# A change to a kernel

A Trainium2 kernel in Tile for eight cores. Each change is traced through the code before it is run; then its result is given, and at the end why.

## The inputs

From the reference program:

~~~python
D_MODEL = 1024
BATCH = 1
SEQ = 1024
DEPTH = 2
N_HEADS_A = 8
HEAD_DIM_A = 64
KV_LATENT = 256
IDX_HEADS = 8
IDX_DIM = 64
TOPK_MAX = 256
Q_BLOCK = 128
SSM_D_INNER = 1024
SSM_HEADS = 16
SSM_HEAD_DIM = SSM_D_INNER // SSM_HEADS
SSM_GROUPS = 2
SSM_STATE = 128
SSM_CONV = 4
SSM_CHUNK = 128
SC_WIDTH = D_MODEL
SC_CONV = 3
D_FF = -(-8 * D_MODEL // (3 * 256)) * 256
EPS = 1e-6
A_SIZES = (N_HEADS_A * HEAD_DIM_A, KV_LATENT, IDX_HEADS * IDX_DIM, IDX_DIM, IDX_HEADS)
B_SIZES = (SSM_D_INNER, SSM_D_INNER + 2 * SSM_GROUPS * SSM_STATE, SSM_HEADS)
D_IN_EVEN = sum(A_SIZES) + sum(B_SIZES)
D_OUT_EVEN = N_HEADS_A * HEAD_DIM_A + SSM_D_INNER
kernel_name = "hybrid_dsa_ssd_shortconv_trunk"
~~~

The reference program's inputs, by name, type and shape, before any split over the cores:

~~~text
x: bfloat16 [1, 1024, 1024]
l0_attn_norm: bfloat16 [1024]
l0_in_w: bfloat16 [1024, 3928]
l0_kv_norm: bfloat16 [256]
l0_w_uk: bfloat16 [8, 64, 256]
l0_w_uv: bfloat16 [8, 256, 64]
l0_conv_w: bfloat16 [4, 1536]
l0_conv_b: bfloat16 [1536]
l0_dt_bias: bfloat16 [16]
l0_A_log: bfloat16 [16]
l0_D: bfloat16 [16]
l0_ssm_norm: bfloat16 [1024]
l0_out_w: bfloat16 [1536, 1024]
l0_ffn_norm: bfloat16 [1024]
l0_w_gate: bfloat16 [1024, 2816]
l0_w_up: bfloat16 [1024, 2816]
l0_w_down: bfloat16 [2816, 1024]
l1_conv_norm: bfloat16 [1024]
l1_in_w: bfloat16 [1024, 3072]
l1_conv_w: bfloat16 [3, 1024]
l1_out_w: bfloat16 [1024, 1024]
l1_ffn_norm: bfloat16 [1024]
l1_w_gate: bfloat16 [1024, 2816]
l1_w_up: bfloat16 [1024, 2816]
l1_w_down: bfloat16 [2816, 1024]
final_norm: bfloat16 [1024]
~~~

## The kernel

This version passes the check below. Parts that the changes do not touch are left out, as marked.

~~~python
import numpy as np
import concourse.bass as bass
import concourse.tile as tile
from concourse import mybir
from concourse.kernels.custom_comms.operand import DstId, remote_transfer
from concourse.libnrt import PhysicalAddress, get_dma_mask_from_physical, logical_to_physical_core_id
dt = mybir.dt
A = mybir.AluOpType
F = mybir.ActivationFunctionType
X = mybir.AxisListType
RG = [list(range(8))]
P = 128
SHARD = ("core_a", "core_b", "hbm")
NBIS = 10
BIG = 1.0e30
# ... lines 16 to 24 left out
def _tables():
    t = np.arange(1024, dtype=np.float32)
    bias = np.where(t[None, :] <= t[:, None], -1e-12 * t[None, :], -1e20).astype(np.float32)
    bias = bias.reshape(8, 128, 1024)
# ... lines 29 to 33 left out
    rows = np.zeros((1024, 40), np.float32)
    rows[:, 0] = 1.0 / n
    rows[:, 1] = 0.25 * np.where(small, 0.5, al / (al + be))
    rows[:, 2] = 0.25 * np.where(small, 0.5, 1.0 / (al + be))
    rows[:, 3] = np.where(small, 0.0, 1.0)
    rows[:, 4] = np.where(small, -1e19, 0.0)
    for c in range(8):
        sl = slice(c * 128, c * 128 + 128)
        for j in range(8):
            rows[sl, 8 + j] = 1.0 if j < c else 0.0
            rows[sl, 16 + j] = 0.0 if j < c else -BIG
            rows[sl, 24 + j] = 1.0 if j == c - 1 else 0.0
            rows[sl, 32 + j] = 1.0 if j == c - 2 else 0.0
    rows = rows.reshape(8, 128, 40)
# ... lines 48 to 50 left out
    return bias, rows, U, ident, maskT
def bc(ap, shape):
    return ap.to_broadcast(shape)
def kernel(tc, ins, outs):
    nc = tc.nc
    ins = {k: v[tuple(slice(None) for _ in v.shape)] for k, v in ins.items()}
    f32, f16, b16 = dt.float32, dt.float16, dt.bfloat16
    V, S, T, G, SY = nc.vector, nc.scalar, nc.tensor, nc.gpsimd, nc.sync
    pid = SY.partition_id()
    par = pid % 2
    parv = V.partition_id() % 2
# ... lines 62 to 64 left out
    with tc.sbuf_pool(name="const", bufs=1) as cp, \
            tc.sbuf_pool(name="wts", bufs=7) as wp, \
            tc.psum_pool(name="psa", bufs=4) as pa:
        pbc = tc.psum_pool(name="psb", bufs=2)
        pb = pbc.__enter__()
        early = tc.sbuf_pool(name="main", bufs=1)
        mp = early.__enter__()
        xb = cp.tile([P, 1024], b16, name="xb")
        xr = cp.tile([P, 1024], f32, name="xr")
        vr = cp.tile([92, P], b16, name="vr")
        sg_t = cp.tile([1, 8], f32, name="sg_t")
        def psa(dtype=f32, shape=(P, 512)):
            return pa.tile(list(shape), dtype, name="a", tag="a")
# ... lines 78 to 83 left out
        def flat(ap):
            return ap.rearrange("p a b -> p (a b)")
        def rstd(src, n, out_r):
            ss = mp.tile([P, 1], f32, name="ss", tag="ss", bufs=2)
            S.activation(junk[:, :n], src, F.Square, accum_out=ss[:])
            G.tensor_scalar(ss[:], ss[:], 1.0 / n, 1e-6, A.mult, A.add)
            G.tensor_tensor(out_r, ss[:], mhalf[:], A.pow)
        def gather(dst, src, pat):
            with tc.collective(replica_groups=RG, shared_outs=[dst], sems=1) as cc:
                (recv,) = cc.sems
                inc = cc.remote_dma_broadcast_einops(dst, src, remote_sem=recv, repeat=pat)
                cc.wait_inc(recv, inc, acquire=[dst])
        def a2a(dst, src):
            with tc.collective(replica_groups=RG, shared_outs=[dst], sems=1) as cc:
                (recv,) = cc.sems
                inc = cc.remote_dma_broadcast_einops(dst, src, remote_sem=recv, rearrange="R p S f -> S p R f")
                cc.wait_inc(recv, inc, acquire=[dst])
        in_w = ins["l0_in_w"].rearrange("(k p) n -> p k n", p=P)
        def gate(ap):
            n = ap.shape[-1]
            SY.dma_start(sg_t[:, 0:n * 4 // 4].bitcast(ap.dtype)[:, 0:n], ap)
        def wload(src, kk, cols, name, t=None):
            if t is None:
                t = wp.tile([P, 8 * 512], b16, name="w", tag="w")[:]
            v = t[:, :kk * cols].rearrange("p (k n) -> p k n", k=kk)
            for k in range(kk):
                for c in range(0, cols, 512):
                    SY.dma_start(v[:, k, c:min(c + 512, cols)], src[:, k, c:min(c + 512, cols)])
            return v
        SY.dma_start(xb[:], ins["x"][0])
        g_at = mp.tile([P, 1024], b16, name="g_at", tag="s16")
        SY.dma_start(g_at[:], ins["l0_attn_norm"].partition_broadcast(P))
        id32 = cp.tile([P, P], f32, name="id32")
        SY.dma_start(id32[:], d_id[:, :])
        w_ii = cp.tile([P, 8, 72], b16, name="w_ii")
        SY.dma_start(w_ii[:], in_w[:, :, 1280:1352])
        SY.dma_start(vr[44:92, :], ins["l0_conv_w"].rearrange("t (k p) -> (t k) p", p=P))
        for i, nm in enumerate(["l0_ssm_norm", "l0_ffn_norm", "l1_conv_norm", "l1_ffn_norm"]):
            SY.dma_start(vr[i * 8:(i + 1) * 8, :], ins[nm].rearrange("(k p) -> k p", p=P))
        SY.dma_start(vr[32:44, :], ins["l1_conv_w"].rearrange("t (k p) -> (t k) p", p=P))
        w_iq = wload(in_w[:, :, 768:1280], 8, 512, "wiq")
        rows = cp.tile([P, 40], f32, name="rows")
        SY.dma_start(rows[:], d_rows[bass.ds(pid, 1), :, :].rearrange("a p n -> (a p) n"))
        bias = mp.tile([P, 1024], f32, name="bias", tag="scr")
        SY.dma_start(bias[:], d_bias[bass.ds(pid, 1), :, :].rearrange("a p n -> (a p) n"))
        w_cv = wload(in_w[:, :, 512:768], 8, 256, "wcv")
        id16 = cp.tile([P, P], f16, name="id16")
        V.tensor_copy(id16[:], id32[:])
        idb = cp.tile([P, P], b16, name="idb")
# ... lines 133 to 140 stand in the diff
        S.preload_act_table_set("natural_log_exp_and_others")
        wz_ = cp.tile([P, 512], b16, name="wz_")
        V.memset(wz_[:], 0.0)
        def warm(n):
            ps = psa()
            for i in range(n):
                T.matmul(ps[:], wz_[:, 0:P], wz_[:], start=True, stop=True)
        junk = cp.tile([P, 1024], b16, name="junk")
        warm(11)
        wik2 = mp.tile([P, 8, 2, 64], b16, name="wik2", tag="wk")
        V.tensor_copy(wik2[:, :, 0], w_ii[:, :, 0:64])
        V.tensor_copy(wik2[:, :, 1], w_ii[:, :, 0:64])
        r0 = mp.tile([P, 1], f32, name="r0")
        s0 = mp.tile([P, 2], f32, name="s0")
        S.activation(junk[:, 0:512], xb[:, 0:512], F.Square, scale=1.0 / 32.0, accum_out=s0[:, 0:1])
        V.tensor_tensor_reduce(junk[:, 512:1024], xb[:, 512:1024], xb[:, 512:1024], 1.0 / 1024.0, 1e-6, A.mult, A.add, s0[:, 1:2])
        V.tensor_tensor(r0[:], s0[:, 0:1], s0[:, 1:2], A.add)
        i_r0 = G.tensor_tensor(r0[:], r0[:], mhalf[:], A.pow).ins
        h32 = mp.tile([P, 1024], f32, name="h32", tag="A4")
        hhi = mp.tile([P, 1024], f16, name="hhi", tag="p1")
        hlo = mp.tile([P, 1024], f16, name="hlo", tag="p2")
        hT = mp.tile([P, 2, 8, P], f16, name="hT")
        for n in range(2):
            sl = slice(n * 512, (n + 1) * 512)
            V.scalar_tensor_tensor(h32[:, sl], xb[:, sl], r0[:], g_at[:, sl], A.mult, A.mult)
            S.copy(hhi[:, sl], h32[:, sl])
            V.tensor_tensor(hlo[:, sl], h32[:, sl], hhi[:, sl], A.subtract)
        for i, src in enumerate((hhi, hlo)):
            for n in range(2):
                sl = slice(n * 512, (n + 1) * 512)
                pt = psa(f16, (P, 1024))
                for k in range(4):
                    T.transpose(pt[:, k * P:(k + 1) * P], src[:, (n * 4 + k) * P:(n * 4 + k + 1) * P], id16[:])
                (S.copy if i == 0 else V.tensor_copy)(hT[:, i].rearrange("p k n -> p (k n)")[:, sl], pt[:, 0:512])
        ptv = psa(b16, (P, 1024))
        T.transpose(ptv[:, 0:92], vr[:], idb[:92, :92])
        gv = cp.tile([P, 92], f32, name="gv")
        V.tensor_copy(gv[:], ptv[:, 0:92])
        pk = psa()
# ... lines 180 to 186 left out
        w_uk = cp.tile([P, 4, 256], b16, name="w_uk")
        w_uv = cp.tile([P, 2, 8, 64], b16, name="w_uv")
        w_dt = cp.tile([P, 8, 16], b16, name="w_dt")
# ... lines 190 to 192 left out
        t_x2 = wp.tile([P, 8 * 512], b16, name="w", tag="w")
        w_x[2] = t_x2[:].rearrange("p (k n) -> p k n", k=8)
        for k in range(8):
            if k == 4:
                gate(ika[0:1, 7, 1, 0:2])
            SY.dma_start(w_x[2][:, k], in_w[:, k, 2376 + 1024:2376 + 1536])
        kvn = mp.tile([P, 256], b16, name="kvn")
        SY.dma_start(kvn[:], ins["l0_kv_norm"].partition_broadcast(P))
        SY.dma_start(w_dt[:], in_w[:, :, 3912:3928])
        dtb = cp.tile([P, 16], b16, name="dtb")
        SY.dma_start(dtb[:], ins["l0_dt_bias"].partition_broadcast(P))
        dD = cp.tile([P, 16], b16, name="dD")
        SY.dma_start(dD[:], ins["l0_D"].partition_broadcast(P))
        alog = cp.tile([P, 16], b16, name="alog")
        SY.dma_start(alog[:], ins["l0_A_log"].partition_broadcast(P))
        U32 = cp.tile([P, P], f32, name="U32")
# ... lines 209 to 214 left out
        cb1 = mp.tile([4, 3, P], b16, name="cb1")
# ... lines 216 to 221 left out
        for g in range(2):
            pq = psa()
# ... lines 224 to 227 left out
            S.copy(flat(iqh[:, g * 2:g * 2 + 2]), pq[:, 0:256])
            V.tensor_tensor(flat(iql[:, g * 2:g * 2 + 2]), pq[:, 0:256], flat(iqh[:, g * 2:g * 2 + 2]), A.subtract)
        pw = psa()
# ... lines 231 to 234 left out
        dgc = cp.tile([P, 48, P], f16, name="dgc", tag="dgc")
        for i in [8, 20, 32, 44, 9, 21, 33, 45, 10, 22, 34, 46, 11, 23, 35, 47, 0, 12, 24, 36, 1, 13, 25, 37, 2, 14, 26, 38]:
            V.tensor_scalar(dgc[:, i, :], id16[:], gv[:, 44 + i:45 + i], None, A.mult)
        for i in [3, 15, 27, 39, 4, 16, 28, 40, 5, 17, 29, 41, 6, 18, 30, 42, 7, 19, 31, 43]:
            G.tensor_scalar(dgc[:, i, :], id16[:], gv[:, 44 + i:45 + i], None, A.mult)
        ind4 = cp.tile([4, 4, P], b16, name="ind4")
        with tc.issue_after(i_r0):
            G.tensor_copy(ind4[:], bc(idb[0:4, 0:4].unsqueeze(2), [4, 4, P]))
        dg = cp.tile([P, 12, P], b16, name="dg")
# ... lines 244 to 247 left out
        mTb = mp.tile([P, P], b16, name="mTb")
# ... lines 249 to 253 left out
        ukT = mp.tile([P, 2, 4, P], b16, name="ukT", tag="wk")
        kvm = mp.tile([P, 512 + 520], f16, name="kvm")
        kva = cp.tile([P, 8, 1032], f16, name="kva", tag="kva")
        qT = mp.tile([P, 4, P], f16, name="qT")
        rc = mp.tile([P, 1], f32, name="rc")
        def p_dt():
            pd = psa()
            for i in range(8):
                T.matmul(pd[:, 0:16], hT[:, 0, i, :], w_dt[:, i, :], start=(i == 0), stop=(i == 7))
            V.tensor_tensor(dts[:], pd[:, 0:16], dtb[:], A.add)
            G.tensor_copy(U16[:], U32[:])
            G.memset(o16[:], 1.0)
            G.tensor_copy(mTb[:], mT32[:])
            G.tensor_scalar(e_[:], dts[:], -1.0, None, A.mult)
            V.tensor_tensor(tmp16[:], dts[:], e_[:], A.min)
            S.activation(nA[:], alog[:], F.Exp)
            S.activation(e_[:], tmp16[:], F.Exp)
            S.activation(e_[:], e_[:], F.Ln, bias=1.0)
            G.tensor_scalar(dts[:], dts[:], 0.0, None, A.max)
            G.tensor_tensor(dts[:], dts[:], e_[:], A.add)
            G.tensor_tensor(an[:], nA[:], dts[:], A.mult)
            G.tensor_scalar(a_[:], an[:], -1.0, None, A.mult)
            G.tensor_copy(ahl[:, 0], a_[:])
            G.tensor_tensor(ahl[:, 1], a_[:], ahl[:, 0], A.subtract)
            G.tensor_scalar(flat(nhl[:]), flat(ahl[:]), -1.0, None, A.mult)
        def p_acs():
            pcs = psa()
# ... lines 281 to 286 left out
            G.tensor_tensor(tmp16[:], tot[:], acs[:], A.subtract)
            S.activation(dec_end[:], tmp16[:], F.Exp)
            S.activation(eacs[:], acs[:], F.Exp)
            S.activation(stm[:, :, 128:130], tot[:].rearrange("p (r e) -> p r e", e=2), F.Exp)
            with tc.issue_after(i_halo[0]):
                G.tensor_tensor(ddt[:], dts[:], dec_end[:], A.mult)
        def p_decay(q4, later=False):
            ps = psa()
            p3 = ps[:].rearrange("p (h n) -> p h n", n=P)
            for i in range(2):
                T.matmul(p3, U16[:], bc(nhl[:, i, q4 * 4:(q4 + 1) * 4].unsqueeze(2), [P, 4, P]), start=(i == 0), stop=False)
            for hh in range(4):
                h = q4 * 4 + hh
                for i in range(2):
                    T.matmul(ps[:, hh * P:(hh + 1) * P], bc(ahl[:, i, h:h + 1], [P, P]), U16[:], start=False, stop=False)
            T.matmul(p3, idb[:], bc(mTb[:].unsqueeze(1), [P, 4, P]), start=False, stop=True)
            ex = lambda: S.activation(flat(dcy[:, q4 * 4:(q4 + 1) * 4]), ps[:], F.Exp)
# ... lines 304 to 306 left out
        def p_ckv():
            pc = psa()
# ... lines 309 to 313 left out
        def p_ukT():
            pu = psa(b16, (P, 1024))
            for j in range(4):
                for ct in range(2):
                    T.transpose(pu[:, (ct * 4 + j) * P:(ct * 4 + j + 1) * P], w_uk[:, j, ct * P:(ct + 1) * P], idb[:])
            S.copy(ukT[:].rearrange("p c j n -> p (c j n)"), pu[:])
        def p_cnT():
            pct = psa(f16, (P, 1024))
# ... lines 322 to 324 left out
        def p_kv():
            pkk = psa()
# ... lines 327 to 330 left out
            pv0 = psa()
# ... lines 332 to 334 left out
            G.memset(vview[:, :, 64:65], 1.0)
# ... lines 336 to 338 left out
        def p_q(part):
            if part == 0:
                pq_[0] = psa()
# ... lines 342 to 346 left out
        acc = mp.tile([P, 1024], f32, name="acc")
        units = [(j, hf) for j in range(4) for hf in range(2)]
        def p_score(j, hf):
# ... lines 350 to 354 left out
            rl = mp.tile([P, 1024], f32, name="rl", tag="rl", bufs=2)
            S.activation(rl[:], il[:], F.Relu)
            ks = slice(hf * 512, (hf + 1) * 512)
            for e in range(2):
                h = 2 * j + e
                V.scalar_tensor_tensor(acc[:, ks], rl[:, e * 512:(e + 1) * 512], iw[:, h:h + 1],
                                       bias[:, ks] if h == 0 else acc[:, ks], A.mult, A.add)
# ... lines 362 to 371 left out
        dgD = mp.tile([P, 8, P], b16, name="dgD")
# ... lines 373 to 379 left out
        def p_xbc(c, cb=None):
            ps = psa()
            for f in range(4):
                if cb and f:
                    cb(f - 1)
                for i in range(8):
                    T.matmul(ps[:, f * P:(f + 1) * P], w_x[c][:, i, f * P:(f + 1) * P], hT[:, 0, i, :], start=(i == 0), stop=(i == 7))
            S.copy(xT[:, c * 4:(c + 1) * 4, 3:131], ps[:].rearrange("p (f n) -> p f n", n=P))
        i_halo, i_scr = [], []
        def p_halo():
            G.tensor_copy(hsm[:], xT[:, :, 128:131])
            gather(hall[:], flat(hsm[:]), "R p f -> S p R f")
            gate(hsm[0:1, 11, 0:2])
            w_z.extend(wload(in_w[:, :, 1352 + i * 512:1352 + (i + 1) * 512], 8, 512, "wz") for i in range(2))
            G.tensor_tensor(hsel[:], hall[:], bc(rows[:, 24:32].unsqueeze(2), [P, 8, 36]), A.mult)
            for st in (4, 2, 1):
                G.tensor_tensor(hsel[:, 0:st], hsel[:, 0:st], hsel[:, st:2 * st], A.add)
            i_halo.append(G.tensor_copy(xT[:, :, 0:3], hsel[:, 0].rearrange("p (k f) -> p k f", f=3)).ins)
        w_z = []
        def p_z(c):
            ps = psa()
            for i in range(8):
                T.matmul(ps[:], hT[:, 0, i, :], w_z[c][:, i, :], start=(i == 0), stop=(i == 7))
            S.activation(zs[:, c * 512:(c + 1) * 512], ps[:], F.Silu)
        def p_conv(c):
            ps = psa()
            T.matmul(ps[:], cb1[:, c, :], ind4[:].rearrange("p a b -> p (a b)"), start=True, stop=False)
            for f in range(4):
                i = c * 4 + f
                o = ps[:, f * P:(f + 1) * P]
                for k in range(4):
                    T.matmul(o, dgc[:, k * 12 + i, :], xT[:, i, k:k + P], start=False, stop=(f == 3 and k == 3))
            S.activation(flat(xcT[:, c * 4:(c + 1) * 4]), ps[:], F.Silu)
        i_xde, i_prm = [], []
        def p_tok():
            pbt = psa(f16, (P, 1024))
            for i in range(2):
                T.transpose(pbt[:, i * P:(i + 1) * P], xcT[:, 8 + i, :], id16[:])
            S.copy(flat(btok[:]), pbt[:, 0:256])
            for g in range(2):
                sl = slice(g * 512, (g + 1) * 512)
                pxt = psa(f16, (P, 1024))
                for i in range(4):
                    T.transpose(pxt[:, i * P:(i + 1) * P], xcT[:, g * 4 + i, :], id16[:])
                S.copy(xs[:, sl], pxt[:, 0:512])
                G.tensor_tensor(hp(xde[:, sl]), hp(xs[:, sl]), bc(ddt[:, g * 8:(g + 1) * 8].unsqueeze(2), [P, 8, 64]), A.mult)
        def p_states():
            for g in range(2):
                ps = psa()
                T.matmul(ps[:], btok[:, g, :], xde[:, g * 512:(g + 1) * 512], start=True, stop=True)
                S.copy(stm[:, g * 4:(g + 1) * 4, 0:128], ps[:].rearrange("p (f n) -> p f n", n=P))
            a2a(sta[:], stm[:])
        def p_scan():
            G.memset(pst[:, 0], 0.0)
            for c in range(7):
                G.tensor_tensor(sc_t[:].rearrange("p (e d) -> p e d", d=64), pst[:, c].rearrange("p (e d) -> p e d", d=64),
                                bc(sta[:, c, 128:130].unsqueeze(2), [P, 2, 64]), A.mult)
                G.tensor_tensor(pst[:, c + 1], sc_t[:], sta[:, c, 0:128], A.add)
            i_prm.append(G.tensor_copy(flat(prm[:]), flat(pst[:])).ins)
            a2a(prv[:], prm[:])
        def p_cb():
            pcb = psa()
            for g in range(2):
                T.matmul(pcb[:, g * P:(g + 1) * P], xcT[:, 8 + g, :], xcT[:, 10 + g, :], start=True, stop=True)
            S.copy(flat(cbT[:]), pcb[:, 0:256])
        def p_dgD():
            for e in range(2):
                G.tensor_copy(dDc[e * 64:(e + 1) * 64, :], dD[e * 64:(e + 1) * 64, :].rearrange("p (k e) -> p k e", e=2)[:, :, e])
            for k in range(8):
                G.tensor_scalar(dgD[:, k, :], idb[:], dDc[:, k:k + 1], None, A.mult)
        def p_xdt():
            G.tensor_tensor(hp(xdt[:]), hp(xs[:]), bc(dts[:].unsqueeze(2), [P, 16, 64]), A.mult)
        def p_MT(g):
            G.tensor_tensor(dcy[:, g * 8:(g + 1) * 8], dcy[:, g * 8:(g + 1) * 8], bc(cbT[:, g].unsqueeze(1), [P, 8, P]), A.mult)
# ... lines 454 to 460 stand in the diff
        sel8 = mp.tile([P, 8], f32, name="sel8")
# ... lines 462 to 467 stand in the diff
            S.activation(sq_[:, sl], scr[:, sl], F.Square, accum_out=c1(22 + n))
        def t_start():
            V.tensor_scalar(c1(MU), c1(20), c1(21), rows[:, 0:1], A.add, A.mult)
            V.tensor_tensor(c1(TMP), c1(MU), c1(MU), A.mult)
            V.tensor_scalar(c1(R_), c1(MU), rows[:, 2:3], -1.0, A.mult, A.mult)
            V.tensor_scalar(c1(S_SQ), c1(22), c1(23), rows[:, 0:1], A.add, A.mult)
            V.tensor_scalar(c1(VAR), c1(S_SQ), c1(TMP), 1e-30, A.subtract, A.max)
# ... lines 475 to 496 stand in the diff
            if j == 3:
                t_half(hf)
        p_dgD()
        unit(0)
        unit(1)
        unit(2)
        unit(3)
        p_xbc(2, lambda f: unit(4 + f))
        p_dt()
# ... lines 506 to 514 stand in the diff
        p_cnT()
        p_decay(1)
        p_kv()
        p_conv(2)
        p_conv(0)
        p_cb()
        p_MT(0)
# ... lines 522 to 531 stand in the diff
            lg = psb()
            for hf in range(2):
                T.matmul(lg[:, hf * 512:(hf + 1) * 512], qT[e * 64:(e + 1) * 64, j, :],
                         kva[e * 64:(e + 1) * 64, hf * 4:(hf + 1) * 4, j * P:(j + 1) * P], start=True, stop=True)
            return lg
        lgs, pps, pts = {}, {}, {}
        lgs[0] = a_lp(0)
        lgs[1] = a_lp(1)
        for it in range(NBIS):
            t_step(it)
        t_end()
        ms.__exit__(None, None, None)
        ET = mybir.EngineType
        ms = tc.manual_schedule(engines={ET.PE, ET.SP, ET.DVE, ET.Activation, ET.Pool})
        ms.__enter__()
        S.preload_act_table_set("natural_log_exp_and_others")
        dex = [p_decay(2, True), p_decay(3, True)]
        p_scan()
        ow = ins["l0_out_w"].rearrange("(k p) n -> p k n", p=P)
        gate(kva[0:1, 7, 0:2])
        w_o = [wload(ow[:, i * 4:(i + 1) * 4, :], 4, 1024, "wo") for i in range(3)]
        on = mp.tile([P, 512], f16, name="on")
        rs8 = mp.tile([P, 8, 1], f32, name="rs8")
        pvt = [None]
        def a_ld(h):
            lg = lgs[h]
            ml = mp.tile([P, 1024], f32, name="ml", tag="rl", bufs=2)
            mx = mp.tile([P, 1], f32, name="mx", tag="mx", bufs=2)
            V.tensor_tensor_reduce(ml[:], lg[:], mb[:], 1.0, -3.0e38, A.add, A.max, mx[:])
            nm = mp.tile([P, 1], f32, name="nm", tag="nm", bufs=2)
            V.tensor_scalar(nm[:], mx[:], -0.125, None, A.mult)
            pp = mp.tile([P, 1024], f16, name="pp", tag="pp", bufs=4)
            return lambda: S.activation(pp[:], ml[:], F.Exp, bias=nm[:], scale=0.125), pp
        def a_tr(pp, h):
            ppt = psa(f16, (P, 1024))
            for s in range(8):
                T.transpose(ppt[:, s * P:(s + 1) * P], pp[:, s * P:(s + 1) * P], id16[:])
            pT = mp.tile([P, 8, P], f16, name="pT", tag="pT", bufs=2)
# ... lines 570 to 575 left out
        def a_pv(h, pT):
            if h % 4 == 0:
                pvt[0] = psa()
# ... lines 579 to 588 left out
        yb = mp.tile([P, 1024], f16, name="yb", tag="ge")
        yT = mp.tile([P, 8, P], f16, name="yT", tag="s16")
        oT = mp.tile([P, 4, P], f16, name="oT")
        po = [None]
        def y_mm(g):
            sl = slice(g * 512, (g + 1) * 512)
            pyo = psa()
            T.matmul(pyo[:], xcT[:, 10 + g, :], flat(prv[:, g * 4:(g + 1) * 4]), start=True, stop=True)
            V.tensor_tensor(hp(yo[:, sl]), hp(pyo[:]), bc(eacs[:, g * 8:(g + 1) * 8].unsqueeze(2), [P, 8, 64]), A.mult)
            pyd = psa()
# ... lines 599 to 602 left out
            V.tensor_tensor(yo[:, sl], pyd[:], yo[:, sl], A.add)
            G.tensor_tensor(yo[:, sl], yo[:, sl], zs[:, sl], A.mult)
        def y_sq(g):
            rstd(yo[:, g * 512:(g + 1) * 512], 512, ry[:, g:g + 1])
        def y_yb(g):
            sl = slice(g * 512, (g + 1) * 512)
            S.activation(yb[:, sl], yo[:, sl], F.Copy, scale=ry[:, g:g + 1])
        ypts = {}
        def y_trp(g):
            ypts[g] = ypt = psa(f16, (P, 1024))
# ... lines 613 to 617 left out
        def o_w(lt, w, first, last, ns=(0, 1)):
            for n in ns:
                for k in range(4):
                    T.matmul(po[n][:, 0:512], lt[:, k, :], w_o[w][:, k, n * 512:(n + 1) * 512],
                             start=(first and k == 0), stop=(last and k == 3))
# ... lines 623 to 652 left out
        warm(2)
# ... lines 654 to 662 left out
        pot = psa(f16, (P, 1024))
# ... lines 664 to 668 left out
        FB = ((0, 4), (4, 4), (8, 3))
        def ffn_w(l, tiles):
            wg = ins[l + "_w_gate"].rearrange("(k p) n -> p k n", p=P)
            wu = ins[l + "_w_up"].rearrange("(k p) n -> p k n", p=P)
            wd = ins[l + "_w_down"].rearrange("(k p) n -> p k n", p=P)
            for ci, (c0, nf) in enumerate(FB):
                yield wload(wg[:, :, c0 * P:(c0 + nf) * P], 8, nf * P, "wg", next(tiles))
                yield wload(wu[:, :, c0 * P:(c0 + nf) * P], 8, nf * P, "wu", next(tiles))
                yield wload(wd[:, c0:c0 + nf, :], nf, 1024, "wd", next(tiles))
        def kd_tiles():
            d = cp.tile([P, 48 * P], f16, name="wD", tag="dgc")[:].bitcast(b16)
            yield d
            k = cp.tile([P, 8 * 1032], f16, name="wK", tag="kva")[:].bitcast(b16)
            yield k[:, 0:4096]
            yield k[:, 4096:8192]
        def t_ffn():
            for i in range(4):
                yield None
            yield from kd_tiles()
            for i in range(2):
                yield mp.tile([P, 4096], b16, name="wL", tag="wL", bufs=3)[:]
        gate(sta[0:1, 7, 0:2])
        g0 = ffn_w("l0", t_ffn())
        W0 = [next(g0) for i in range(2)]
        gate(prv[0:1, 7, 0:2])
        W0 += [next(g0) for i in range(5)]
        for n in range(2):
            sl = slice(n * 512, (n + 1) * 512)
            V.tensor_tensor(xr[:, sl], po[n][:, 0:512], xb[:, sl], A.add)
        g_fin = xb
        early.__exit__(None, None, None)
        pbc.__exit__(None, None, None)
        pyc = tc.psum_pool(name="psy", bufs=4, reuse_waits="tile")
        py = pyc.__enter__()
        late = tc.sbuf_pool(name="late", bufs=1, reuse_waits="tile")
        mp = late.__enter__()
        def psy():
            return [py.tile([P, 512], f32, name="y", tag="y") for n in range(2)]
# ... lines 707 to 717 stand in the diff
            return logical_to_physical_core_id(lg, 0, trn_type="TRN2")
        def xfer(src_phys, to, dst, src, recv, engines):
            dp = phys_of(to)
            pa_ = PhysicalAddress.from_phys(dp)
            return remote_transfer(dst_ids=[DstId(rid=pa_.rid, pnc=pa_.pnc)], dma_engine_mask=engines,
                                   remote_sem=recv.sem, src=src, dst=dst)
        def mask_of(a_, b_):
            return get_dma_mask_from_physical(a_, phys_of(b_))
        def pick(mask, n):
            out = 0
            for e in range(16):
                if mask >> e & 1 and n:
                    out |= 1 << e
                    n -= 1
            assert n == 0
            return out
        def swap(dst, src):
            recv = lsems.pop(0)
            for arm in tc.SwitchCoreId([OP], n=128):
                lg = arm.logical
                m = pick(mask_of(arm.pa.phys, lg ^ 1), 16)
                cc.remote_dma_fused([xfer(arm.pa.phys, lg ^ 1, dst, src, recv, m)])
            cc.wait_inc(recv, 16, acquire=[dst])
        def to_slot(dst):
            recv = lsems.pop(0)
            for arm in tc.SwitchCoreId([OP], n=128):
                lg, ph = arm.logical, arm.pa.phys
                m = pick(mask_of(ph, lg ^ 1), 16)
                cc.remote_dma_fused([xfer(ph, lg ^ 1, dst[:, lg % 2], dst[:, lg % 2], recv, m)])
            cc.wait_inc(recv, 16, acquire=[dst[:]])
        def to_first(dst, src):
            near, far = lsems.pop(0), lsems.pop(0)
            for arm in tc.SwitchCoreId([OP], n=128):
                lg, ph = arm.logical, arm.pa.phys
                r = lg % 8
                cs = slice((r % 2) * 512, (r % 2 + 1) * 512)
                m = mask_of(ph, lg - r)
                cc.remote_dma_fused([xfer(ph, lg - r, dst[r // 4][:, r % 4 // 2, cs], src[:], (near, far)[r // 4], m)])
                if r == 0:
                    for i, sem in enumerate((near, far)):
                        n = sum(bin(mask_of(phys_of(lg + j), lg)).count("1") for j in range(i * 4, i * 4 + 4))
                        cc.wait_inc(sem, n, acquire=[dst[i][:]])
        def late_gather(dst, src, pat):
            recv = lsems.pop(0)
            inc = cc.remote_dma_broadcast_einops(dst, src, remote_sem=recv, repeat=pat)
            cc.wait_inc(recv, inc, acquire=[dst])
        HS = (slice(0, 512), slice(512, 1024))
        class Norm:
            def __init__(self, x):
                self.x = x
                self.ss = mp.tile([P, 2], f32, name="s2", tag="s2", bufs=2)
            def sq(self, n):
                S.activation(junk[:, HS[n]], self.x[:, HS[n]], F.Square, accum_out=self.ss[:, n:n + 1])
            def r(self):
                self.rn = mp.tile([P, 1], f32, name="rn", tag="rn", bufs=2)
                V.tensor_scalar(self.rn[:], self.ss[:, 0:1], self.ss[:, 1:2], 1024e-6, A.add, A.add)
                G.tensor_tensor(self.rn[:], self.rn[:], mhalf[:], A.pow)
            def h(self):
                self.hn = [mp.tile([P, 512], f16, name="hn", tag="hn", bufs=4) for n in range(2)]
                for n in range(2):
                    V.tensor_scalar(self.hn[n][:], self.x[:, HS[n]], self.rn[:], 32.0, A.mult, A.mult)
            def t(self, ps=None):
                self.pt = [psa(f16, (P, 1024)) for n in range(2)]
                for n in range(2):
                    for k in range(4):
                        T.transpose(self.pt[n][:, k * P:(k + 1) * P], self.hn[n][:, k * P:(k + 1) * P], id16[:])
            def out(self, gi, n, o):
                V.tensor_tensor(o.rearrange("p (k n) -> p k n", n=P), self.pt[n][:, 0:512].rearrange("p (k n) -> p k n", n=P),
                                bc(gv[:, gi * 8 + n * 4:gi * 8 + n * 4 + 4].unsqueeze(2), [P, 4, P]), A.mult)
            def outs(self, gi):
                o = [mp.tile([P, 512], f16, name="hc", tag="hc", bufs=4) for n in range(2)]
                for n in range(2):
                    self.out(gi, n, o[n][:])
                return o
        class Red(Norm):
# ... lines 793 to 805 stand in the diff
        nr = Norm(xr)
        nr.sq(0)
        nr.sq(1)
        nr.r()
        nr.h()
        warm(9)
# ... lines 812 to 824 stand in the diff
            V.memset(t[:], 0.0)
# ... lines 826 to 862 stand in the diff
                    else:
                        red.h()
                self.gu(1)
                self.act(1)
                for j in range(4):
                    for n in range(2):
                        self.dn(j, n)
                if gates:
                    gates(self.gt)
                r = None
                if mid:
                    red.t()
                    r = red.outs(mid)
                self.gu(2)
                self.act(2)
                for n in range(2):
                    for j in range(4, 11):
                        self.dn(j, n)
                return r
        w1 = ins["l1_in_w"].rearrange("(k p) n -> p k n", p=P)
# ... lines 883 to 896 stand in the diff
        red.a(1)
        g1 = ffn_w("l1", t_ffn())
        W1 = [next(g1) for i in range(4)]
        gate(red.yR[1][0:1, 510:512])
        W1 += list(g1)
        cvh = [mp.tile([P, 4, 130], b16, name=f"cvh{i}") for i in range(2)]
        bsb = [mp.tile([P, 512], f32, name=f"bsb{i}") for i in range(2)]
        ycT = [[mp.tile([P, 2, P], b16, name=f"ycT{i}{a}") for a in range(2)] for i in range(2)]
        halo_s = mp.tile([P, 8], b16, name="halo_s")
        def proj(o, i, t, f):
            for k in range(8):
                T.matmul(o, Wc[i][:, k, f * P:(f + 1) * P], hc[t][k // 4][:, (k % 4) * P:(k % 4 + 1) * P], start=(k == 0), stop=(k == 7))
        def proj_cv(t, f):
            ps = psa()
            proj(ps[:, 0:P], 0, t, f)
            proj(ps[:, P:2 * P], 1, t, f)
            csb = mp.tile([P, P], f32, name="csb", tag="csb", bufs=3)
            S.copy(csb[:], ps[:, 0:P])
            V.tensor_tensor(cvh[t][:, f, 2:130], ps[:, P:2 * P], csb[:], A.mult)
        def proj_b(t, a):
            ps = psa()
            for f in (0, 1):
                proj(ps[:, f * P:(f + 1) * P], 2, t, 2 * a + f)
            S.copy(bsb[t][:, a * 256:(a + 1) * 256], ps[:, 0:256])
        cps = {}
        def conv(t, a, fs=(0, 1)):
            if 0 in fs:
                cps[t, a] = psa()
            for f in fs:
                for k in range(3):
                    T.matmul(cps[t, a][:, f * P:(f + 1) * P], dg[:, k * 4 + 2 * a + f, :], cvh[t][:, 2 * a + f, k:k + P], start=(k == 0), stop=(k == 2))
        def conv_m(t, a):
            V.tensor_tensor(flat(ycT[t][a][:]), cps[t, a][:, 0:256], bsb[t][:, a * 256:(a + 1) * 256], A.mult)
        def conv_o(t, y, k, n):
            T.matmul(y[n][:], ycT[t][k // 2][:, k % 2, :], Wc[3][:, k, HS[n]], start=(k == 0), stop=(k == 3))
        def conv_outs(t, y):
            for k, n in ((0, 0), (0, 1), (1, 0), (1, 1), (2, 0), (3, 0), (2, 1), (3, 1)):
# ... lines 934 to 949 left out
        late_gather(halo_a[:], halo_s[:], "R p f -> S p R f")
# ... lines 951 to 960 left out
        V.tensor_tensor(hm[:], halo_a[:], bc(rows[:, 32:40].unsqueeze(2), [P, 8, 8]), A.mult)
        hs = mp.tile([P, 8], f32, name="hs")
        V.tensor_reduce(hs[:], hm[:].rearrange("p r f -> p f r"), axis=X.X, op=A.add)
        V.tensor_copy(cvh[0][:, :, 0:2], hs[:].rearrange("p (k f) -> p k f", f=2))
        conv_m(1, 1)
        y1 = psy()
        conv_outs(1, y1)
        red = Red(1, y1)
        red.a(0)
        red.a(1)
        conv(0, 0)
        proj_b(0, 1)
        conv(0, 1)
        conv_m(0, 0)
        conv_m(0, 1)
        y0 = psy()
        conv_outs(0, y0)
        red.b(0)
        red.b(1)
        red.r()
        red.h()
        warm(5)
        red.t()
        h2 = red.outs(3)
        def finish(red):
            fo = mp.tile([P, 512], b16, name="fo", tag="fo", bufs=2)
            cs = bass.ds(parv * 512, 512)
            V.scalar_tensor_tensor(fo[:], red.x[:, cs], red.rn[:], g_fin[:, cs], A.mult, A.mult)
            to_first(fas[red.t_], fo)
        def store(t):
            for q in range(4):
                r0_ = (2 * q + t) * P
                SY.dma_start(outs[0][0][r0_:r0_ + P, :], fas[t][q // 2][:, q % 2, :])
        f1 = Ffn(W1, h2)
        h2 = f1.run(Red(0, y0), 3)
        f0 = Ffn(W1, h2)
        red = Red(1, f1.y)
# ... lines 998 to 1005 stand in the diff
        late_coll.__exit__(None, None, None)
        store(1)
        store(0)
        ms.__exit__(None, None, None)
        late.__exit__(None, None, None)
        pyc.__exit__(None, None, None)
~~~

## The check

Each version is built for the chip and then run in the instruction-level simulator with its race detector on. The run must end, and the outputs must be finite and agree with the reference within bounds. A version can fail by a data race, a semaphore race, a deadlock, NaN or inf, wrong values, a read of memory that it has not written, or a refusal by the build. The simulator fills memory that was never written with NaN and refuses most reads of bytes that still belong to an earlier tile. Tile gives a tile its slot at its first write; tiles of one tag take their slots in the order in which the code first writes them, while other ready work may be reordered; a deadlock over slots is found when the kernel is built.

## Change 1, to the kernel above

~~~diff
--- before.py
+++ after.py
@@ -133,8 +133,8 @@
         V.tensor_copy(idb[:], id32[:])
         mhalf = cp.tile([P, 1], f32, name="mhalf")
         V.memset(mhalf[:], -0.5)
-        half = cp.tile([P, 1], f32, name="half")
-        V.memset(half[:], 0.5)
+        nq = cp.tile([P, 1], f32, name="nq")
+        V.memset(nq[:], -(0.25 - 2.0 ** -15))
         io8 = cp.tile([P, 8], f32, name="io8")
         for i in range(8):
             V.memset(io8[:, i:i + 1], float(i + 1))
@@ -454,7 +454,7 @@
         sm = mp.tile([P, 40], f32, name="sm")
         def c1(i, n=1):
             return sm[:, i:i + n]
-        S_SUM, S_SQ, MU, VAR, SG, LO, NLO, R_, IR, T_, G_, CNT, RR, THR, TMP = range(15)
+        S_SUM, S_SQ, MU, VAR, SG, LO, NLO, R_, IR, T_, G_, CNT, RR, THR, TMP, SM_ = range(16)
         scr = mp.tile([P, 1024], f32, name="scr", tag="scr")
         s16 = mp.tile([P, 1024], f16, name="s16", tag="s16")
         ge = mp.tile([P, 1024], f16, name="ge", tag="ge")
@@ -462,6 +462,8 @@
         m8 = mp.tile([P, 8], f32, name="m8")
         mb = mp.tile([P, 1024], b16, name="mb")
         sq_ = mp.tile([P, 1024], f32, name="sq_")
+        s32 = mp.tile([P, 1024], f32, name="s32")
+        cnb = mp.tile([P, 11], f32, name="cnb")
         def t_half(n):
             sl = slice(n * 512, (n + 1) * 512)
             i_scr.append(V.scalar_tensor_tensor(scr[:, sl], acc[:, sl], -1e19, acc[:, sl], A.is_gt, A.mult, accum_out=c1(20 + n)).ins)
@@ -475,22 +477,31 @@
             G.tensor_tensor(c1(SG), c1(VAR), mhalf[:], A.pow)
             V.tensor_scalar(c1(IR), c1(SG), rows[:, 2:3], None, A.mult)
             V.tensor_scalar(c1(NLO), c1(SG), c1(R_), rows[:, 1:2], A.mult, A.add)
-            S.activation(s16[:], acc[:], F.Relu, scale=c1(IR), bias=c1(NLO))
+            S.activation(s16[:, 0:512], acc[:, 0:512], F.Relu, scale=c1(IR), bias=c1(NLO))
+            V.tensor_scalar(s16[:, 512:1024], acc[:, 512:1024], c1(IR), c1(NLO), A.mult, A.add)
             V.memset(c1(T_), 0.125)
+            G.tensor_scalar(c1(SM_), c1(IR), rows[:, 4:5], None, A.mult)
+        def t_cnt0():
+            S.activation(junk[:], s16[:], F.Sign, bias=nq[:], accum_out=c1(34))
+            G.tensor_scalar(c1(34), c1(34), 0.5, 512.0, A.mult, A.add)
+        def t_s32():
+            G.tensor_scalar(s32[:], acc[:], c1(IR), c1(NLO), A.mult, A.add)
         def t_step(it):
             st = 0.25 * 2.0 ** -(it + 1)
-            V.tensor_scalar(ge[:], s16[:], c1(T_), None, A.is_ge, A.add, accum_out=c1(CNT))
-            V.tensor_scalar(c1(G_), c1(CNT), 255.5, st, A.is_ge, A.mult)
+            cnt = c1(24 + it)
+            V.tensor_scalar(ge[:], s16[:], c1(T_), None, A.is_ge, A.add, accum_out=cnt)
+            V.tensor_scalar(c1(G_), cnt, 255.5, st, A.is_ge, A.mult)
             V.scalar_tensor_tensor(c1(T_), c1(T_), (-st / 2 if it < NBIS - 1 else 0.0), c1(G_), A.add, A.add)
         def t_end():
-            V.tensor_scalar(ge[:], s16[:], c1(T_), None, A.is_ge, A.add, accum_out=c1(CNT))
-            V.scalar_tensor_tensor(scr[:], ge[:], -1e32, acc[:], A.mult, A.add)
+            V.scalar_tensor_tensor(cnb[:], c1(24, 11), 255.5, c1(24, 11), A.is_lt, A.mult)
+            V.scalar_tensor_tensor(scr[:], s16[:], c1(T_), s32[:], A.is_lt, A.mult)
+            V.tensor_reduce(c1(CNT), cnb[:], axis=X.X, op=A.max)
             V.max(m8[:], scr[:])
-            V.tensor_scalar(c1(RR), c1(CNT), -1.0, 256.0, A.mult, A.add)
-            V.tensor_scalar(c1(RR), c1(RR), 8.0, 1.0, A.min, A.max)
+            G.tensor_scalar(c1(RR), c1(CNT), -1.0, 256.0, A.mult, A.add)
+            G.tensor_scalar(c1(RR), c1(RR), 8.0, 1.0, A.min, A.max)
             V.scalar_tensor_tensor(sel8[:], io8[:], c1(RR), m8[:], A.is_equal, A.mult, accum_out=c1(THR))
-            V.tensor_scalar(c1(THR), c1(THR), rows[:, 3:4], rows[:, 4:5], A.mult, A.add)
-            V.tensor_scalar(mb[:], acc[:], c1(THR), -BIG, A.is_lt, A.mult)
+            V.tensor_scalar(c1(THR), c1(THR), rows[:, 3:4], c1(SM_), A.mult, A.add)
+            V.tensor_scalar(mb[:], s32[:], c1(THR), -BIG, A.is_lt, A.mult)
         def unit(ui):
             j, hf = units[ui]
             p_score(j, hf)
@@ -506,9 +517,9 @@
         unit(7)
         t_start()
         p_ckv()
-        p_ukT()
         p_xbc(0)
         p_xbc(1)
+        p_ukT()
         p_halo()
         p_acs()
         p_decay(0)
@@ -522,10 +533,12 @@
         p_conv(1)
         p_q(0)
         p_tok()
+        t_s32()
         p_xdt()
         p_q(1)
         p_z(0)
         p_states()
+        t_cnt0()
         p_z(1)
         def a_lp(h):
             j, e = h // 2, h % 2
@@ -707,11 +720,13 @@
         OP = mybir.EngineType.Pool
         xx = mp.tile([P, 2, 1024], f32, name="xx")
         hh = [mp.tile([P, 2, 512], f16, name=f"hh{i}") for i in range(2)]
+        h_own = [mp.tile([P, 512], f16, name="hn", tag="hn", bufs=4) for i in range(2)]
+        h_oth = [mp.tile([P, 512], f16, name=f"h_oth{i}") for i in range(2)]
         yRs = [[mp.tile([P, 512], b16, name=f"yR{i}{n}") for n in range(2)] for i in range(6)]
         halo_a = mp.tile([P, 8, 8], b16, name="halo_a")
         fas = [[mp.tile([P, 2, 1024], b16, name=f"fa{i}{j}") for j in range(2)] for i in range(2)]
         late_coll = tc.collective(replica_groups=RG, sems=20,
-                                  shared_outs=[t[:] for t in (xx, *hh, *yRs[0], *yRs[1], *yRs[2], *yRs[3], *yRs[4], *yRs[5], halo_a, *fas[0], *fas[1])])
+                                  shared_outs=[t[:] for t in (xx, *h_oth, *yRs[0], *yRs[1], *yRs[2], *yRs[3], *yRs[4], *yRs[5], halo_a, *fas[0], *fas[1])])
         cc = late_coll.__enter__()
         lsems = list(cc.sems)
         def phys_of(lg):
@@ -793,13 +808,15 @@
             def __init__(self, t, y):
                 super().__init__(xx[:, t])
                 self.t_, self.y, self.yR = t, y, yRs.pop(0)
-            def a(self, n):
+            def send(self, n):
                 yS = mp.tile([P, 512], b16, name="yS", tag="yS", bufs=4)
                 S.copy(yS[:], self.y[n][:])
                 swap(self.yR[n][:], yS[:])
-                self.own(n)
             def own(self, n):
                 V.tensor_tensor(xx[:, self.t_, HS[n]], self.y[n][:], xx[:, self.t_, HS[n]], A.add)
+            def a(self, n):
+                self.send(n)
+                self.own(n)
             def b(self, n):
                 V.tensor_tensor(xx[:, self.t_, HS[n]], self.yR[n][:], xx[:, self.t_, HS[n]], A.add)
                 self.sq(n)
@@ -812,13 +829,14 @@
         nr.t()
         def own(dst):
             return dst[:, bass.ds(parv, 1)].rearrange("p a n -> p (a n)")
+        def oth(dst):
+            return dst[:, bass.ds(1 - parv, 1)].rearrange("p a n -> p (a n)")
         for n in range(2):
-            nr.out(1, n, own(hh[n]))
-            to_slot(hh[n])
+            nr.out(1, n, h_own[n][:])
+            swap(h_oth[n][:], h_own[n][:])
         V.tensor_copy(own(xx), xr[:])
         to_slot(xx)
-        warm(8)
-        gate(hh[1][0:1, 1, 510:512])
+        gate(h_oth[1][0:1, 510:512])
         SY.dma_start(g_fin[:], ins["final_norm"].partition_broadcast(P))
         W0 += list(g0)
         for t in (*fas[0], *fas[1]):
@@ -826,37 +844,47 @@
         V.tensor_scalar(g_fin[:], g_fin[:], 32.0, None, A.mult)
         for i in range(12):
             G.tensor_scalar(dg[:, i, :], idb[:], gv[:, 32 + i:33 + i], None, A.mult)
+        def gate_up(W, h, ci):
+            c0, nf = FB[ci]
+            ps = [psa(), psa()]
+            for q in range(2):
+                for f in range(nf):
+                    for k in range(8):
+                        T.matmul(ps[q][:, f * P:(f + 1) * P], W[ci * 3 + q][:, k, f * P:(f + 1) * P],
+                                 h[k // 4][:, (k % 4) * P:(k % 4 + 1) * P], start=(k == 0), stop=(k == 7))
+            return ps
+        def gated(ps, o, n):
+            sg = mp.tile([P, 512], f32, name="sg", tag="sg", bufs=2)
+            S.activation(sg[:, :n], ps[0][:, :n], F.Silu)
+            V.tensor_tensor(o, ps[1][:, :n], sg[:, :n], A.mult)
         class Ffn:
-            def __init__(self, W, h):
+            def __init__(self, W, h, g0=None):
                 self.W, self.h, self.y = W, h, psy()
-                self.gt = mp.tile([P, 11, P], b16, name="gt", tag="gt", bufs=2)
+                self.ahead = g0 is not None
+                self.g0 = mp.tile([P, 4, P], b16, name="g0", tag="g0", bufs=2)[:] if g0 is None else g0
+                self.gt = mp.tile([P, 7, P], b16, name="gt", tag="gt", bufs=2)
                 self.ps = {}
             def gu(self, ci):
-                c0, nf = FB[ci]
-                ps = self.ps[ci] = [psa(), psa()]
-                for q in range(2):
-                    for f in range(nf):
-                        for k in range(8):
-                            T.matmul(ps[q][:, f * P:(f + 1) * P], self.W[ci * 3 + q][:, k, f * P:(f + 1) * P],
-                                     self.h[k // 4][:, (k % 4) * P:(k % 4 + 1) * P], start=(k == 0), stop=(k == 7))
+                self.ps[ci] = gate_up(self.W, self.h, ci)
             def act(self, ci):
                 c0, nf = FB[ci]
-                n = nf * P
-                sg = mp.tile([P, 512], f32, name="sg", tag="sg", bufs=2)
-                S.activation(sg[:, :n], self.ps[ci][0][:, :n], F.Silu)
-                V.tensor_tensor(flat(self.gt[:, c0:c0 + nf]), self.ps[ci][1][:, :n], sg[:, :n], A.mult)
+                gated(self.ps[ci], flat(self.g0 if ci == 0 else self.gt[:, c0 - 4:c0 - 4 + nf]), nf * P)
+            def g(self, j):
+                return self.g0[:, j, :] if j < 4 else self.gt[:, j - 4, :]
             def dn(self, j, n):
-                T.matmul(self.y[n][:], self.gt[:, j, :], self.W[(j // 4) * 3 + 2][:, j % 4, HS[n]], start=(j == 0), stop=(j == 10))
+                T.matmul(self.y[n][:], self.g(j), self.W[(j // 4) * 3 + 2][:, j % 4, HS[n]], start=(j == 0), stop=(j == 10))
             def run(self, red=None, mid=None, after=None, gates=None):
                 if red:
                     red.a(0)
                     red.a(1)
-                self.gu(0)
+                if not self.ahead:
+                    self.gu(0)
                 if red:
                     red.b(0)
                     red.b(1)
                     red.r()
-                self.act(0)
+                if not self.ahead:
+                    self.act(0)
                 if red:
                     if after:
                         after()
@@ -883,14 +911,20 @@
         ow1 = ins["l1_out_w"].rearrange("(k p) n -> p k n", p=P)
         Wc = []
         def load_conv(gt):
-            gate(gt[0:1, 4, 0:2])
+            gate(gt[0:1, 0, 0:2])
             for base in (1024, 2048, 0):
                 Wc.append(wload(w1[:, :, bass.ds(par * 512 + base, 512)], 8, 512, "w1"))
             Wc.append(wload(ow1, 4, 1024, "wo1", mp.tile([P, 4096], b16, name="wL", tag="wL", bufs=3)[:]))
         hc = {}
-        f1 = Ffn(W0, [hh[n][:, 1] for n in range(2)])
+        gt01 = mp.tile([P, 2, 512], b16, name="gt01")
+        gv01 = [gt01[:, t].rearrange("p (f n) -> p f n", n=P) for t in range(2)]
+        for h_, slot in ((h_own, own), (h_oth, oth)):
+            gated(gate_up(W0, h_, 0), slot(gt01), 512)
+            for n in range(2):
+                V.tensor_copy(slot(hh[n]), h_[n][:])
+        f1 = Ffn(W0, [hh[n][:, 1] for n in range(2)], gv01[1])
         f1.run(gates=load_conv)
-        f0 = Ffn(W0, [hh[n][:, 0] for n in range(2)])
+        f0 = Ffn(W0, [hh[n][:, 0] for n in range(2)], gv01[0])
         hc[1] = f0.run(Red(1, f1.y), 2)
         red = Red(0, f0.y)
         red.a(0)
@@ -998,8 +1032,9 @@
         f0.run(red, after=lambda: finish(red))
         last = Red(0, f0.y)
         last.a(0)
+        last.send(1)
         last.b(0)
-        last.a(1)
+        last.own(1)
         last.b(1)
         last.r()
         finish(last)
~~~

### Trace

1. Hunks in order.
- `half` becomes `nq`, a [P,1] constant.
- `SM_` is index 15 of `sm`. New early tiles are `s32` (4 KiB per partition) and `cnb` (44 B).
- `t_start` splits the `s16` write into two halves. `t_cnt0` and `t_s32` are new. `t_step` keeps each count in columns 24 to 33, and `t_end` works from stored counts and `s32`.
- `p_ukT` moves behind two `p_xbc`. `t_s32` and `t_cnt0` are placed in the middle.
- `h_own` takes tag `hn`; `h_oth` is shared; `hh` is no longer shared.
- `Red.a` is split. `swap` replaces two `to_slot` calls, and one `warm` goes.
- `gate_up` and `gated` become functions. `gt` shrinks to 7 tiles, and `g0` and `gt01` are new.
- The tail sends its second half before `b(0)`.

2. Does dropping the recount change CNT? With `NBIS = 10`, trip 0 tests T=0.125 with st=0.125, so T becomes 0.1875 or 0.0625. Trip 5 has st=2^-8 and moves by 2^-9. Trip 9 has st=2^-12, and T either stays or rises by 2^-12. Trip 8 moved by st/2=2^-12, so the final T is always the upper end of the bracket. That is the smallest tested threshold with a count below 256, or 0.25 if every count was at least 256. Counts grow as T falls, so the maximum of those below 255.5 is the count at the final T. Only 0.25 is never tested by a step.

3. Who counts at 0.25? `t_cnt0` does, with Sign of `s16 - (0.25 - 2^-15)`. The fp16 spacing below 0.25 is 2^-13, so no value lands on zero. The sum S of 1024 signs gives `0.5*S + 512`, exactly the number at or above 0.25. It goes to column 34. `c1(24, 11)` is 24:35: ten columns from the steps and one from here, all inside the 40 of `sm`. Every column is written before `cnb` reads it.

4. Are the candidates in `scr` right? The new line is `(s16 < T) * s32`, so excluded elements become 0 where they used to become about -1e32. Could a zero beat a candidate? T lies above 0 and the wanted element is within the last bracket, normally positive in `s32`, so `V.max` takes it before any zero. A threshold below the mapped range was already outside the reach of the old bisection. Adding NLO absorbs the -1e-12 index term of `bias`, so exact ties at the threshold may keep an extra key. That needs equal scores at rank 256 and would alter few weights.

5. Small rows: `rows[:, 3]` is 0, so THR becomes `SM_ = IR * -1e19`. Masked `s32` is about -1e20*IR and live `s32` is near 0, so the mask separates them. VAR is at least 1e-30, so SG is at most 1e15 and IR at most about 1.25e14. The masked product is about -1e34, finite in fp32. Large rows get SM_ = 0.

6. Is the second half of `s16` finite? `V.tensor_scalar(s16[:, 512:1024], acc[:, 512:1024], c1(IR), c1(NLO), ...)` has no Relu. A masked column holds about -1e20, and fp16 ends at 65504, so the store overflows, presumably to -inf; the Trainium skill does not say how VectorE casts it. Every core has masked columns there. Readers are `is_ge` (0), `is_lt` (1) and Sign. The activation-table page says infinities after the affine step take the function's special result, and -1 is the natural one for Sign. `scr` multiplies the comparison result by `s32`, never `s16` itself, so no 0*inf arises. The infinity is confined to `s16` and cannot reach an output. The check requires finite outputs; whether the simulator also objects to an intermediate infinity is not printed. This stays a risk.

7. Engines and operands. `t_s32` and the small `G.tensor_scalar` lines use SBUF only, which the GPSIMD rule on PSUM allows. `nq[:]` is a [P,1] bias. `cnb`, `s32` and `CNT` are fp32, so the reduce has no low-precision output. `acc` is complete before `t_s32`, since `t_start` follows unit 7. Visible lines no longer name `half`. `p_ukT` still precedes `p_kv` and `p_q`.

8. Slots of `hn`: `nr.h()` writes two tiles first, then `nr.out` writes `h_own[0]` and `h_own[1]`, giving slots 0 to 3. The next `red.h()` takes 0 and 1, freed after `nr.t()`. The one after takes 2 and 3, freed after the send, the two matmul groups and the copy into `hh`, all earlier in code. No cycle forms.

9. Exchange. `swap(h_oth[n][:], h_own[n][:])` sends to `lg ^ 1`, with `h_oth` in `shared_outs` and `acquire=[dst]` on the wait. `hh` is now filled locally: `own` writes index parv, `oth` writes index 1 - parv. Both indices are written before `hh[n][:, 1]` or `hh[n][:, 0]` is read. Semaphores: 2 swaps, 1 `to_slot(xx)`, 12 from six Reds, 4 from two `to_first`, 1 gather, total 20, matching `sems=20`.

10. FFN indices. `gt01` holds [P,2,512] and each `gated` fills one slot with 512 columns. `gv01[t]` views it as [P,4,P]. Chunk 1 goes to `gt[:, 0:4]`, chunk 2 to `gt[:, 4:7]`, and `g(j)` reads j-4, up to 6. `dn` starts at j=0 and stops at 10. `load_conv` reads `gt[0:1, 0, 0:2]`, the old index 4, after `act(1)`. W0[0] and W0[1] exist before `gate_up`.

11. PSUM: two `pt` banks, two for own, two for oth through four `psa` slots. The third pair waits for `nr.out`, already issued. `gated` frees each pair. The gate on `h_oth[1]` waits only for the peer's send, which needs no later SP load.

12. Tail: `send(1)` and `own(1)` together are the old `a(1)`. `own(1)` still precedes `b(1)`, and `yS` has four buffers.

13. Late space grows by about 4 KiB (`h_oth` 2, `gt01` 2, `g0` 2, `gt` minus 2), early by about 4. Totals cannot be formed because of omitted lines.

14. Weighing: races, slots and semaphores close. The riskiest new access is the overflowing fp16 half of `s16`; it closes for outputs because `is_ge`, `is_lt` and Sign consume it, and `scr` multiplies `s32`. The forecast is a pass, with an intermediate infinity as the main way to be wrong.

Verdict before the run: it passes the check (chance of passing: 64 in 100).

### Result

The version produced NaN or inf.

~~~text
concourse.bass_interp.WorkerFailure: Worker process crashed during simulation: 1 (exit code 1), 2 (exit code 1), 3 (exit code 1), 4 (exit code 1), 5 (exit code 1), 6 (exit code 1), 7 (exit code 1), 8 (exit code 1)
Worker 1 raised bass_rust.NonfiniteError: s16_507 has 65536 nonfinite elements, 50%
(The other workers' errors are in this exception's `raised`, and on stderr.)
~~~

## Trying a fix

Step 6 found it: the second half of `s16` lacks the Relu. `s16_507` is that tile, and 65536, 50%, is its 128 x 512 elements, all masked where worker 1 stopped. The fp16 store needs a clamp at 0; an fp32 pass through `scr` keeps the engine split.

~~~diff
--- before.py
+++ after.py
@@ -479,5 +479,6 @@
             V.tensor_scalar(c1(NLO), c1(SG), c1(R_), rows[:, 1:2], A.mult, A.add)
             S.activation(s16[:, 0:512], acc[:, 0:512], F.Relu, scale=c1(IR), bias=c1(NLO))
-            V.tensor_scalar(s16[:, 512:1024], acc[:, 512:1024], c1(IR), c1(NLO), A.mult, A.add)
+            V.tensor_scalar(scr[:, 512:1024], acc[:, 512:1024], c1(IR), c1(NLO), A.mult, A.add)
+            V.tensor_scalar(s16[:, 512:1024], scr[:, 512:1024], 0.0, None, A.max)
             V.memset(c1(T_), 0.125)
             G.tensor_scalar(c1(SM_), c1(IR), rows[:, 4:5], None, A.mult)
~~~

Masked products, at most about 1e34 in size, stay finite in fp32 `scr` and become 0 in `s16`, as the Relu gave. `scr` is free by then: its squares feed the variance, and `t_end` rewrites it whole. No tile or space is added. What remains is a second fault hidden behind the first, in the threshold selection by `s32` or the late exchange; the trace's other steps make that unlikely. Chance of passing: 82 in 100.

The patched version passed the check.

The run confirms that clamping before the fp16 store clears the nonfinite tile and that no later fault in the check was hidden behind it; the patched version was not run on a chip. It cures the fault and keeps each engine's half of the store. What it gives up is the single Vector instruction for the second half: there are now two, and the second waits on the first through `scr`. The first half kept its Relu, so it needs no mending.

## Why change 1 failed

The rule comes from the message: the run can stop on a nonfinite intermediate tile even where its readers, as here, only compare it or take its sign. In the passing kernel `S.activation(s16[:], acc[:], F.Relu, ...)` clamped negatives before the store. The `-1e20` of `bias` passes fp16's 65504 in magnitude for any IR above about 6.6e-16. Neither version was run on a chip, and nothing printed shows harm there.

The trace in hindsight. Step 6 went wrong. It found the line, the missing Relu and the overflow, then wrote "The infinity is confined to `s16` and cannot reach an output" and that the check "requires finite outputs". It said that an objection to an intermediate infinity "is not printed" and left it as "a risk". Following the consumers was the wrong test. Counting the masked columns from 512 on for any one of cores 0 to 3 would have given half the tile.

Step 14 repeats the error by closing the case through the consumers. It did rank this line as the riskiest access and the infinity as the main way to be wrong, yet it still forecast a pass. Recounted, steps 3 and 9 hold: column 34 counts at 0.25, and the late semaphores sum to 20.

Step 2 is right that the final T is the upper bracket end, but its claim about CNT misses one case: if the count at 0.25 is itself 256 or more, `cnb` is all zeros, so CNT is 0 and RR becomes 8 where the old recount gave 1. Step 4 says only that exact ties may keep an extra key, and the run does not decide that. The patched version has the same lines for both and passes, so neither is the fault.

To carry over. When a change drops a clamp before a store to fp16, multiply the mask constant by the scale and compare with 65504 at that store; in a check that rejects nonfinite intermediates, harmless consumers do not close the question.
